# Output and down projections moved to token-major layout with shared stationary operands, plus a new residual, normalisation and store tail

A Trainium2 kernel in Tile, reviewed for correctness before it was run.

## The reference

~~~python
import jax, jax.numpy as jnp
from jax import lax
import numpy as np
D_MODEL = 2048
BATCH = 1
SEQ = 256
DEPTH = 1
CHUNK = 64
D_A = 768
K_A = 31
POOL_WINDOWS = (2, 4, 8, 16)
N_POOL_GROUPS = 4
POOL_GROUP = 128
D_B = N_POOL_GROUPS * POOL_GROUP
D_C = 768
K_C = 3
D_IN = 2 * D_A + D_B + 3 * D_C
N_BRANCH = 3
D_FF = 4 * D_MODEL
EPS = 1e-6
kernel_name = "hybrid_conformer_pool_shortconv_gated"
def rmsnorm(x, g):
    xf = x.astype(jnp.float32)
    y = xf * lax.rsqrt(jnp.mean(xf * xf, axis=-1, keepdims=True) + EPS)
    return (y * g.astype(jnp.float32)).astype(x.dtype)
def layernorm(x, g, b):
    xf = x.astype(jnp.float32)
    mu = jnp.mean(xf, axis=-1, keepdims=True)
    xc = xf - mu
    var = jnp.mean(xc * xc, axis=-1, keepdims=True)
    y = xc * lax.rsqrt(var + EPS) * g.astype(jnp.float32) + b.astype(jnp.float32)
    return y.astype(x.dtype)
def causal_dwconv(u, w):
    k, c = w.shape
    return lax.conv_general_dilated(
        u, w[:, None, :].astype(u.dtype), window_strides=(1,), padding=[(k - 1, 0)],
        dimension_numbers=("NWC", "WIO", "NWC"), feature_group_count=c)
def multiscale_pool(u, w_grp, scale):
    b, s, _ = u.shape
    ug = u.reshape(b, s, N_POOL_GROUPS, POOL_GROUP).astype(jnp.float32)
    cs = jnp.cumsum(ug, axis=1)
    pos = jnp.arange(1, s + 1, dtype=jnp.float32)
    means = []
    for gi, w in enumerate(POOL_WINDOWS):
        c = cs[:, :, gi]
        lag = jnp.pad(c, ((0, 0), (w, 0), (0, 0)))[:, :s]
        cnt = jnp.minimum(pos, float(w))[None, :, None]
        means.append((c - lag) / cnt)
    pooled = (jnp.stack(means, axis=2) - ug).astype(u.dtype)
    mixed = jnp.einsum("bsgc,gcd->bsgd", pooled, w_grp)
    return mixed.reshape(b, s, D_B) * scale
def setup_inputs(seed: int = 0) -> dict:
    key = jax.random.key(seed)
    ks = jax.random.split(key, 24)
    f32 = jnp.float32
    nrm = lambda k, shape, scale: jax.random.normal(k, shape, f32) * scale
    L, D = DEPTH, D_MODEL
    return {
        "x": jax.random.normal(ks[0], (BATCH, SEQ, D), f32),
        "g_mix": 1.0 + nrm(ks[1], (L, D), 0.02),
        "w_in": nrm(ks[2], (L, D, D_IN), D ** -0.5),
        "w_gate": nrm(ks[3], (L, D, N_BRANCH * D), D ** -0.5),
        "b_gate": nrm(ks[4], (L, N_BRANCH * D), 0.01),
        "b_glu": nrm(ks[5], (L, 2 * D_A), 0.01),
        "w_dw_a": nrm(ks[6], (L, K_A, D_A), K_A ** -0.5),
        "b_dw_a": nrm(ks[7], (L, D_A), 0.01),
        "ln_g_a": 1.0 + nrm(ks[8], (L, D_A), 0.02),
        "ln_b_a": nrm(ks[9], (L, D_A), 0.01),
        "w_a_out": nrm(ks[10], (L, D_A, D), D_A ** -0.5),
        "w_pool_grp": nrm(ks[11], (L, N_POOL_GROUPS, POOL_GROUP, POOL_GROUP), POOL_GROUP ** -0.5),
        "pool_scale": 1.0 + nrm(ks[12], (L, D_B), 0.02),
        "w_b_out": nrm(ks[13], (L, D_B, D), D_B ** -0.5),
        "w_dw_c": nrm(ks[14], (L, K_C, D_C), K_C ** -0.5),
        "w_c_out": nrm(ks[15], (L, D_C, D), D_C ** -0.5),
        "w_o": nrm(ks[16], (L, D, D), D ** -0.5),
        "g_mlp": 1.0 + nrm(ks[17], (L, D), 0.02),
        "w_up": nrm(ks[18], (L, D, D_FF), D ** -0.5),
        "w_down": nrm(ks[19], (L, D_FF, D), 0.5 * D_FF ** -0.5),
        "g_final": 1.0 + nrm(ks[20], (D,), 0.02),
    }
def reference(x, g_mix, w_in, w_gate, b_gate, b_glu, w_dw_a, b_dw_a, ln_g_a, ln_b_a, w_a_out,
              w_pool_grp, pool_scale, w_b_out, w_dw_c, w_c_out, w_o, g_mlp, w_up, w_down, g_final):
    b, s, d = x.shape
    for l in range(DEPTH):
        h = rmsnorm(x, g_mix[l])
        z = h @ w_in[l]
        za = z[..., : 2 * D_A] + b_glu[l]
        zb = z[..., 2 * D_A: 2 * D_A + D_B]
        zc = z[..., 2 * D_A + D_B:]
        ua = za[..., :D_A] * jax.nn.sigmoid(za[..., D_A:])
        va = causal_dwconv(ua, w_dw_a[l]) + b_dw_a[l]
        va = jax.nn.silu(layernorm(va, ln_g_a[l], ln_b_a[l]))
        ya = va @ w_a_out[l]
        yb = multiscale_pool(zb, w_pool_grp[l], pool_scale[l]) @ w_b_out[l]
        gb, gc, xv = zc[..., :D_C], zc[..., D_C: 2 * D_C], zc[..., 2 * D_C:]
        yc = (gb * causal_dwconv(gc * xv, w_dw_c[l])) @ w_c_out[l]
        gates = jax.nn.sigmoid(h @ w_gate[l] + b_gate[l]).reshape(b, s, N_BRANCH, d)
        merged = gates[:, :, 0] * ya + gates[:, :, 1] * yb + gates[:, :, 2] * yc
        x = x + merged @ w_o[l]
        h2 = rmsnorm(x, g_mlp[l])
        x = x + jnp.square(jax.nn.relu(h2 @ w_up[l])) @ w_down[l]
    return rmsnorm(x, g_final)
_first_inputs = setup_inputs
def setup_inputs(seed=0):
    import zlib
    import numpy as np
    out = dict(_first_inputs(seed))
    spreads = {}
    factors = {'g_mix': 2.92,
     'b_gate': 22.136,
     'b_glu': 64.0,
     'b_dw_a': 40.641,
     'ln_g_a': 64.0,
     'ln_b_a': 64.0,
     'pool_scale': 33.347,
     'g_mlp': 19.592,
     'g_final': 8.278}
    for name, (base, spread) in spreads.items():
        noise = np.random.default_rng([zlib.crc32(name.encode()), seed]).standard_normal(out[name].shape)
        drawn = base * np.exp(spread * noise) if base else spread * noise
        out[name] = __import__('jax').numpy.asarray(drawn.astype(out[name].dtype))
    for name, factor in factors.items():
        out[name] = (out[name] * factor).astype(out[name].dtype)
    return out
_narrow_inputs = setup_inputs
def setup_inputs(seed=0):
    out = dict(_narrow_inputs(seed))
    wider = {'ln_g_a': 6.17, 'ln_b_a': 12.0, 'pool_scale': 3.31, 'g_final': 3.24}
    for name, times in wider.items():
        mean = out[name].mean()
        out[name] = (mean + times * (out[name] - mean)).astype(out[name].dtype)
    return out
_drawn_inputs = setup_inputs
def setup_inputs(seed=0):
    import zlib
    import numpy as np
    out = dict(_drawn_inputs(seed))
    spreads = {}
    factors = {}
    for name, (base, spread) in spreads.items():
        noise = np.random.default_rng([zlib.crc32(name.encode()), seed]).standard_normal(out[name].shape)
        drawn = base * np.exp(spread * noise) if base else spread * noise
        out[name] = __import__('jax').numpy.asarray(drawn.astype(out[name].dtype))
    for name, factor in factors.items():
        out[name] = (out[name] * factor).astype(out[name].dtype)
    return out
~~~

## The kernel before

This version passed the check below.

~~~python
from contextlib import ExitStack
import concourse.bass as bass
import concourse.tile as tile
from concourse import mybir
from concourse._compat import with_exitstack
F32 = mybir.dt.float32
F32R = mybir.dt.float32r
AF = mybir.ActivationFunctionType
ALU = mybir.AluOpType
P = 128
S = 256
D = 2048
KT = 16
DA = 768
NA = 6
NB = 4
NCB = 6
KA = 31
WINDOWS = (2, 4, 8, 16)
DFF = 8192
NQ = 4
EPS = 1e-6
C_GMLP, C_GFIN = 0, 16
C_BGATE = 32
C_BA = 80
C_BG = 86
C_BDW = 92
C_LNG = 98
C_LNB = 104
C_WDW = 110
C_PSC = C_WDW + NA * KA
C_WDC = C_PSC + NB
C_ID = C_WDC + NCB * 3
NPAR = C_ID + P
T_IN = 0
T_GATE = T_IN + 34
T_O = T_GATE + 48
T_UP = T_O + 16
T_DOWN = T_UP + 64
N_CB = NB + NCB
A_TURN = {(6, 2): 0, (6, 1): 1, (6, 0): 2, (6, -1): 3, (7, 2): 4, (7, 1): 5, (7, 0): 6, (7, -1): 7}
@with_exitstack
def hybrid_trunk(ctx: ExitStack, tc: tile.TileContext, xT, wst, wcb, wa, par_d, wpool_d, outT):
    nc = tc.nc
    const = ctx.enter_context(tc.tile_pool(name="const", bufs=1))
    wraw = ctx.enter_context(tc.tile_pool(name="wraw", bufs=3))
    whi = ctx.enter_context(tc.tile_pool(name="whi", bufs=2))
    wlo = ctx.enter_context(tc.tile_pool(name="wlo", bufs=2))
    actp = ctx.enter_context(tc.tile_pool(name="actp", bufs=1))
    tmp = ctx.enter_context(tc.tile_pool(name="tmp", bufs=2))
    tmp1 = ctx.enter_context(tc.tile_pool(name="tmp1", bufs=1))
    psum = ctx.enter_context(tc.tile_pool(name="psum", bufs=4, space=bass.MemoryType.PSUM))
    par = const.tile([P, NPAR], F32, name="par")
    col_d = const.tile([P, 1], F32, name="col_d")
    col_a = const.tile([P, 1], F32, name="col_a")
    ones_a = const.tile([P, P], F32, name="ones_a")
    ones = const.tile([P, P], F32, name="ones")
    mhalf = const.tile([P, 2], F32, name="mhalf")
    inv = const.tile([P, 16], F32, name="inv")
    R = const.tile([P, S], F32, name="R")
    ssq = const.tile([P, 2, S], F32, name="ssq")
    hact = actp.tile([P, KT, 2 * S], F32R, name="hact")
    yact = actp.tile([P, KT, 2 * S], F32R, name="yact")
    def pcol(c):
        return par[:, c:c + 1]
    def bc2(t):
        return t.unsqueeze(1).to_broadcast([P, 2, S])
    serial = [0]
    fg = [None, None]
    class W:
        def __init__(self, src, nk=KT, parts=1, home=None):
            n = serial[0]
            serial[0] += 1
            self.src = src
            self.raw = wraw.tile([P, KT, P], F32, name=f"raw{n}", tag="raw")
            if home is not None:
                self.hi, self.lo = home
                return
            self.hi = whi.tile([P, KT, P], F32R, name=f"hi{n}", tag="hi")
            self.lo = wlo.tile([P, KT, P], F32R, name=f"lo{n}", tag="lo")
            for i in range(parts):
                self.load(slice(i * nk // parts, (i + 1) * nk // parts))
            parts = max(parts, 2)
            for i in range(parts):
                self.prep(slice(i * nk // parts, (i + 1) * nk // parts))
        def load(self, ks):
            nc.sync.dma_start(self.raw[:, ks], self.src[:, ks])
        def prep(self, ks):
            fg[1] = nc.scalar.copy(self.hi[:, ks], self.raw[:, ks])
            fg[0] = nc.vector.tensor_sub(self.lo[:, ks], self.raw[:, ks], self.hi[:, ks].bitcast(F32))
    def mm_hi(ps, w, act, k, ak, start=False, stop=False):
        nc.tensor.matmul(ps, w.hi[:, k, :], act[:, ak, :], start=start, stop=stop)
    def mm_lo(ps, w, act, k, ak):
        nc.tensor.matmul(ps[:, S:2 * S], w.lo[:, k, :], act[:, ak, 0:S], start=False, stop=False)
    def group(ps, w, act, ks, aks=None):
        aks = aks or ks
        n = len(ks)
        head = max(n - 2, 1)
        for i in range(head):
            mm_hi(ps, w, act, ks[i], aks[i], start=i == 0)
        for i in range(n):
            mm_lo(ps, w, act, ks[i], aks[i])
        for i in range(head, n):
            mm_hi(ps, w, act, ks[i], aks[i], stop=i == n - 1)
    ALLK = list(range(KT))
    def ps_pair(name):
        return psum.tile([P, 2, 2 * S], F32, name=name, tag="ps")
    stream = [(wst[T_IN + i], KT, {2: 4, 3: 2}.get(i, 1)) for i in range(2, 34)]
    for q in range(8):
        for b in (2, 1, 0):
            stream += [(wst[T_GATE + 6 * q + 2 * b + h], KT) for h in range(2)]
            if (q, b) in A_TURN:
                stream.append((wa[A_TURN[q, b]], 2 * NA))
        stream += [(wcb[2 * q + h], N_CB) for h in range(2)]
        if (q, -1) in A_TURN:
            stream.append((wa[A_TURN[q, -1]], 2 * NA))
    stream += [(wst[T_O + j], KT) for j in range(KT)]
    for q in range(NQ):
        stream += [(wst[T_UP + q * KT + j], KT) for j in range(KT)]
        stream += [(wst[T_DOWN + q * KT + j], KT) for j in range(KT)]
    ahead = []
    def next_w():
        while stream and len(ahead) < 2:
            ahead.append(W(*stream.pop(0)))
        return ahead.pop(0)
    def gemm_pair(act, name, mid=None, n=0):
        ps = ps_pair(name)
        for h in range(2):
            group(ps[:, h, :], next_w(), act, ALLK)
            if h == 0:
                if mid:
                    mid()
                pump(n)
        return ps
    def gemm_pair_after(act, name):
        ps = ps_pair(name)
        ws = [next_w() for h in range(2)]
        body, rest = range(KT - 2), range(KT - 2, KT)
        for h in range(2):
            for k in body:
                mm_hi(ps[:, h, :], ws[h], act, k, k, start=k == 0)
            if h == 0:
                for k in body:
                    mm_lo(ps[:, h, :], ws[h], act, k, k)
        for h in range(2):
            for k in (rest if h == 0 else range(KT)):
                mm_lo(ps[:, h, :], ws[h], act, k, k)
            for k in rest:
                mm_hi(ps[:, h, :], ws[h], act, k, k, stop=k == KT - 1)
        return ps
    def settle(ps, name):
        cr = tmp.tile([P, 2, S], F32, name=f"cr_{name}", tag="cr")
        nc.scalar.copy(cr, ps[:, :, S:2 * S])
        zs = tmp.tile([P, 2, S], F32, name=f"zs_{name}", tag="zs")
        nc.vector.tensor_add(zs, ps[:, :, 0:S], cr)
        return zs
    def split(dst, src):
        nc.scalar.copy(dst[..., 0:S], src)
        nc.vector.tensor_sub(dst[..., S:2 * S], src, dst[..., 0:S].bitcast(F32))
    def row_stat(terms, col, power, dst, name):
        st = {}
        def gather():
            ps = st["ps"] = ps_pair(f"rs_{name}")
            for n, t in enumerate(terms):
                for h in range(2):
                    nc.tensor.matmul(ps[:, h, 0:1], t[:, h * P:(h + 1) * P], col, start=n == 0,
                                     stop=n == len(terms) - 1)
            ms = tmp1.tile([P, 2], F32, name=f"ms_{name}", tag="ms")
            nc.vector.tensor_scalar(ms, ps[:, :, 0], EPS, None, ALU.add)
            if power:
                nc.gpsimd.tensor_tensor(ms, ms, mhalf, ALU.pow)
            else:
                nc.vector.reciprocal(ms, ms)
            dg = st["dg"] = tmp1.tile([P, 2, P], F32, name=f"dg_{name}", tag="dg")
            for h in range(2):
                nc.vector.tensor_scalar(dg[:, h, :], par[:, C_ID:C_ID + P], ms[:, h:h + 1], None, ALU.mult)
        def spread():
            r = st["ps"][:, 1, S:2 * S]
            nc.tensor.matmul(r, ones, st["dg"].rearrange("p a b -> p (a b)"), start=True, stop=True)
            if dst is not None:
                nc.scalar.copy(dst, r)
            return r
        return gather, spread
    def fold(t, name):
        o = tmp1.tile([P, S], F32, name=f"fold_{name}", tag="fold")
        nc.vector.tensor_add(o, t[:, 0, :], t[:, 1, :])
        return o
    xstack = ExitStack()
    xpool = xstack.enter_context(tc.tile_pool(name="xpool", bufs=1))
    xg = xpool.tile([P, KT + KT * S], F32, name="xg")
    xraw = xg[:, KT:].rearrange("p (k s) -> p k s", s=S)
    quarters = [yact[:, 4 * i:4 * i + 4, :].rearrange("p a (b m) -> p (a b) m", m=P) for i in range(4)]
    first = [W(wst[T_IN + i], home=quarters[2 * i:2 * i + 2]) for i in range(2)]
    cuts = (0, 2, 4, 8, 12, 16)
    for k0, k1 in zip(cuts, cuts[1:]):
        c0 = 0 if k0 == 0 else KT + k0 * S
        c1 = KT + k1 * S
        nc.sync.dma_start(xg[:, c0:c1], xT[:, c0:c1])
        for w in first:
            w.load(slice(k0, k1))
    nc.vector.memset(ones, 1.0)
    warm = ps_pair("warm")
    for i in range(8):
        nc.tensor.matmul(warm[:, 0, 0:P], ones, ones, start=True, stop=True)
    nc.vector.memset(col_d, 1.0 / D)
    nc.vector.memset(col_a, 1.0 / DA)
    nc.vector.memset(ones_a, 1.0 / DA)
    nc.vector.memset(mhalf, -0.5)
    for i in range(16):
        nc.gpsimd.memset(inv[:, i:i + 1], 1.0 / (i + 1))
    zstack = ExitStack()
    zp = zstack.enter_context(tc.tile_pool(name="zp", bufs=1, side="right"))
    upad = zp.tile([P, NA, KA - 1 + S], F32, name="upad")
    va = zp.tile([P, NA, S], F32, name="va")
    bpad = zp.tile([P, NB, 16 + S], F32, name="bpad")
    cpad = zp.tile([P, NCB, 2 + S], F32, name="cpad")
    cv = zp.tile([P, NCB, S], F32, name="cv")
    wp_hi = zp.tile([P, NB, P], F32R, name="wp_hi")
    wp_lo = zp.tile([P, NB, P], F32R, name="wp_lo")
    nc.gpsimd.memset(upad[:, :, 0:KA - 1], 0.0)
    nc.gpsimd.memset(bpad[:, :, 0:16], 0.0)
    nc.gpsimd.memset(cpad[:, :, 0:2], 0.0)
    ps0 = ps_pair("za0")
    for k0, k1 in zip(cuts, cuts[1:]):
        ks = range(k0, k1)
        for k in ks:
            nc.scalar.activation(hact[:, k, 0:S], xraw[:, k, :], AF.Copy, scale=xg[:, k:k + 1])
            nc.vector.scalar_tensor_tensor(hact[:, k, S:2 * S], xraw[:, k, :], xg[:, k:k + 1],
                                           hact[:, k, 0:S].bitcast(F32), ALU.mult, ALU.subtract)
        for w in first:
            w.prep(slice(k0, k1))
        last = k1 == KT
        for i, w in enumerate(first):
            for k in (ks[:-1] if last else ks):
                mm_hi(ps0[:, i, :], w, hact, k, k, start=k == 0)
        for i, w in enumerate(first):
            for k in ks:
                mm_lo(ps0[:, i, :], w, hact, k, k)
        if last:
            for i, w in enumerate(first):
                mm_hi(ps0[:, i, :], w, hact, KT - 1, KT - 1, stop=True)
    total = {}
    def rms_input():
        with tc.issue_after(fg[0].ins), tc.issue_after(fg[1].ins):
            for c in range(8):
                sq = tmp.tile([P, 2, S], F32, name=f"sq{c}", tag="sq")
                nc.scalar.activation(sq, xraw[:, 2 * c:2 * c + 2, :], AF.Square)
                if c == 0:
                    nc.vector.tensor_copy(ssq, sq)
                else:
                    nc.vector.tensor_add(ssq, ssq, sq)
            total["in"] = fold(ssq, "in")
    def rows(zs):
        nc.vector.tensor_mul(zs, zs, bc2(R))
    bg = []
    def pump(n):
        with tc.issue_after(fg[0].ins):
            for _ in range(min(n, len(bg))):
                f = bg.pop(0)
                if f is None:
                    return
                f()
    late = []
    def run_late():
        for f in [f for n, f in late if n <= 0]:
            f()
        late[:] = [(n - 1, f) for n, f in late if n > 0]
    def conv_ops(i):
        def first():
            nc.vector.tensor_scalar(va[:, i, :], upad[:, i, 0:S], pcol(C_WDW + i * KA), pcol(C_BDW + i),
                                    ALU.mult, ALU.add)
        def step(k):
            nc.vector.scalar_tensor_tensor(va[:, i, :], upad[:, i, k:k + S], pcol(C_WDW + i * KA + k),
                                           va[:, i, :], ALU.mult, ALU.add)
        bg.append(first)
        for k in range(1, KA):
            bg.append(lambda k=k: step(k))
    def evict_a(ps, i):
        zs = settle(ps, f"a{i}")
        rows(zs)
        sg = tmp.tile([P, S], F32, name=f"sg{i}", tag="sq")
        nc.scalar.activation(sg, zs[:, 1, :], AF.Sigmoid, bias=pcol(C_BG + i))
        nc.vector.scalar_tensor_tensor(upad[:, i, KA - 1:], zs[:, 0, :], pcol(C_BA + i), sg, ALU.add, ALU.mult)
        conv_ops(i)
    def chan_sum(src, name):
        t3 = tmp1.tile([P, 2, S], F32, name=f"t3{name}", tag="t3")
        nc.vector.tensor_add(t3, src[:, 0:2, :], src[:, 2:4, :])
        nc.vector.tensor_add(t3, t3, src[:, 4:6, :])
        return t3
    def layernorm_a():
        v2 = upad[:, :, 0:S]
        st = {}
        def mean_sum():
            st["t"] = fold(chan_sum(va, "mu"), "mu")
        def center():
            ps = ps_pair("ps_mu")
            nc.tensor.matmul(ps[:, 0, 0:S], ones_a, st["t"], start=True, stop=True)
            mu = tmp1.tile([P, S], F32, name="mu", tag="mu")
            nc.scalar.copy(mu, ps[:, 0, 0:S])
            for c in range(3):
                s2 = slice(2 * c, 2 * c + 2)
                nc.vector.tensor_sub(va[:, s2, :], va[:, s2, :], bc2(mu))
                nc.scalar.activation(v2[:, s2, :], va[:, s2, :], AF.Square)
        def var_sum():
            t = fold(chan_sum(v2, "var"), "var")
            rs = st["rs"] = tmp1.tile([P, S], F32, name="rs", tag="mu")
            st["g"], st["s"] = row_stat((t,), col_a, True, rs, "ln")
        def fin(c):
            s2 = slice(2 * c, 2 * c + 2)
            nc.vector.tensor_mul(va[:, s2, :], va[:, s2, :], bc2(st["rs"]))
            sg = tmp.tile([P, 2, S], F32, name=f"lsg{c}", tag="sq")
            ln = tmp.tile([P, 2, S], F32, name=f"lln{c}", tag="zs")
            for h in range(2):
                i = 2 * c + h
                nc.scalar.activation(sg[:, h, :], va[:, i, :], AF.Sigmoid, bias=pcol(C_LNB + i), scale=pcol(C_LNG + i))
                nc.scalar.activation(ln[:, h, :], va[:, i, :], AF.Identity, bias=pcol(C_LNB + i), scale=pcol(C_LNG + i))
            nc.vector.tensor_mul(ln, ln, sg)
            split(yact[:, s2, :], ln)
        bg.extend([None, mean_sum, None, center, None, var_sum, None, lambda: st["g"](), None, lambda: st["s"](), None])
        for c in range(3):
            bg.extend([lambda c=c: fin(c), None])
    def evict_b(ps, g0):
        zs = settle(ps, f"b{g0}")
        nc.vector.tensor_mul(bpad[:, g0:g0 + 2, 16:], zs, bc2(R))
        for g in (g0, g0 + 1):
            w = WINDOWS[g]
            src = bpad[:, g, :]
            step = 1
            while step < w:
                dst = tmp.tile([P, 16 + S], F32, name=f"bs{g}_{step}", tag="bs")
                lo = 2 * step - 1
                nc.vector.tensor_add(dst[:, lo:], src[:, lo:], src[:, lo - step:16 + S - step])
                src = dst
                step *= 2
            pl = tmp.tile([P, S], F32, name=f"pl{g}", tag="sq")
            n = w - 1
            nc.vector.tensor_mul(pl[:, 0:n], src[:, 16:16 + n], inv[:, 0:n])
            nc.vector.tensor_sub(pl[:, 0:n], pl[:, 0:n], bpad[:, g, 16:16 + n])
            nc.vector.scalar_tensor_tensor(pl[:, n:], src[:, 16 + n:], 1.0 / w, bpad[:, g, 16 + n:],
                                           ALU.mult, ALU.subtract)
            sp = tmp.tile([P, 2 * S], F32R, name=f"sp{g}", tag="sp")
            split(sp, pl)
            late.append((1, lambda g=g, sp=sp: pool_map(g, sp)))
    def pool_map(g, sp):
            pm = ps_pair(f"pm{g}")[:, 0, 0:S]
            nc.tensor.matmul(pm, wp_hi[:, g, :], sp[:, 0:S], start=True, stop=False)
            nc.tensor.matmul(pm, wp_hi[:, g, :], sp[:, S:2 * S], start=False, stop=False)
            nc.tensor.matmul(pm, wp_lo[:, g, :], sp[:, 0:S], start=False, stop=True)
            mx = tmp.tile([P, S], F32, name=f"mx{g}", tag="sq")
            nc.scalar.activation(mx, pm, AF.Copy, scale=pcol(C_PSC + g))
            split(yact[:, NA + g, :], mx)
    def evict_c(ps, i):
        zs = settle(ps, f"c{i}")
        rows(zs)
        nc.vector.tensor_mul(cpad[:, i, 2:], zs[:, 0, :], zs[:, 1, :])
        nc.vector.tensor_scalar(cv[:, i, :], cpad[:, i, 0:S], pcol(C_WDC + 3 * i), None, ALU.mult)
        for k in (1, 2):
            nc.vector.scalar_tensor_tensor(cv[:, i, :], cpad[:, i, k:k + S], pcol(C_WDC + 3 * i + k), cv[:, i, :],
                                           ALU.mult, ALU.add)
    def evict_gb(ps, i):
        zs = settle(ps, f"gb{i}")
        rows(zs)
        nc.vector.tensor_mul(zs, zs, cv[:, i:i + 2, :])
        split(yact[:, NA + NB + i:NA + NB + i + 2, :], zs)
    while len(ahead) < 2:
        ahead.append(W(*stream.pop(0)))
    nc.sync.dma_start(par, par_d)
    ps1 = gemm_pair(hact, "za1", mid=rms_input)
    r_gather, r_spread = row_stat((total["in"],), col_d, True, R, "in")
    ps2 = gemm_pair(hact, "za2", mid=r_gather)
    r_spread()
    evict_a(ps0, 0)
    evict_a(ps1, 1)
    evict_a(ps2, 2)
    wp_raw = tmp.tile([P, NB, P], F32, name="wp_raw", tag="mg")
    nc.sync.dma_start(wp_raw, wpool_d)
    for i in range(3, NA):
        ps = gemm_pair(hact, f"za{i}", n=3)
        evict_a(ps, i)
        pump(3)
    layernorm_a()
    nc.scalar.copy(wp_hi, wp_raw)
    nc.vector.tensor_sub(wp_lo, wp_raw, wp_hi.bitcast(F32))
    for g in (0, 2):
        ps = gemm_pair(hact, f"zb{g}", mid=run_late, n=1)
        evict_b(ps, g)
        pump(1)
    for i in range(NCB):
        ps = gemm_pair(hact, f"zc{i}", mid=run_late, n=3)
        evict_c(ps, i)
        pump(3)
    for i in range(0, NCB, 2):
        ps = gemm_pair(hact, f"zg{i}", n=3)
        evict_gb(ps, i)
        pump(3)
    xstack.close()
    gstack = ExitStack()
    gp = gstack.enter_context(tc.tile_pool(name="gp", bufs=1))
    ga = gp.tile([P, KT, S], F32, name="ga")
    acc = gp.tile([P, KT, S], F32, name="acc")
    mstack = ExitStack()
    def gate(q, b, dst):
        ps = gemm_pair(hact, f"g{q}_{b}", n=4)
        zs = settle(ps, f"g{q}_{b}")
        rows(zs)
        for h in range(2):
            nc.scalar.activation(dst[:, h, :], zs[:, h, :], AF.Sigmoid, bias=pcol(C_BGATE + 16 * b + 2 * q + h))
        pump(4)
    def out_cb(q, gb, gc):
        ps_c, ps_b = ps_pair(f"yc{q}"), ps_pair(f"yb{q}")
        for h in range(2):
            w = next_w()
            group(ps_c[:, h, :], w, yact, list(range(NCB)), list(range(NA + NB, KT)))
            group(ps_b[:, h, :], w, yact, list(range(NCB, N_CB)), list(range(NA, NA + NB)))
        s2 = acc[:, 2 * q:2 * q + 2, :]
        zs = settle(ps_c, f"yc{q}")
        nc.vector.tensor_mul(s2, zs, gc)
        zs = settle(ps_b, f"yb{q}")
        nc.vector.tensor_mul(zs, zs, gb)
        nc.vector.tensor_add(s2, s2, zs)
    def out_a(q):
        ps = ps_pair(f"ya{q}")
        w = next_w()
        for h in range(2):
            group(ps[:, h, :], w, yact, list(range(h * NA, (h + 1) * NA)), list(range(NA)))
        s2 = acc[:, 2 * q:2 * q + 2, :]
        zs = settle(ps, f"ya{q}")
        nc.vector.tensor_mul(zs, zs, ga[:, 2 * q:2 * q + 2, :])
        nc.vector.tensor_add(zs, s2, zs)
        split(merged[:, 2 * q:2 * q + 2, :], zs)
    for q in range(8):
        if q == 6:
            while bg:
                pump(len(bg))
            zstack.close()
            mp = mstack.enter_context(tc.tile_pool(name="mp", bufs=1, side="right"))
            merged = mp.tile([P, KT, 2 * S], F32R, name="merged")
        gb = tmp1.tile([P, 2, S], F32, name=f"gb{q}", tag="gb")
        gc = tmp1.tile([P, 2, S], F32, name=f"gc{q}", tag="gc")
        for b, dst in ((2, gc), (1, gb), (0, ga[:, 2 * q:2 * q + 2, :])):
            gate(q, b, dst)
            if (q, b) in A_TURN:
                out_a(A_TURN[q, b])
        out_cb(q, gb, gc)
        if (q, -1) in A_TURN:
            out_a(A_TURN[q, -1])
    gstack.close()
    rpool = ctx.enter_context(tc.tile_pool(name="rpool", bufs=1))
    xres = rpool.tile([P, KT, S], F32, name="xres")
    nc.scalar.dma_start(xres.rearrange("p k s -> p (k s)"), xT[:, KT:])
    for j in range(0, KT, 2):
        ps = (gemm_pair_after if j == 0 else gemm_pair)(merged, f"o{j}")
        zs = settle(ps, f"o{j}")
        xs = xres[:, j:j + 2, :]
        nc.vector.tensor_add(xs, xs, zs)
        for h in range(2):
            nc.scalar.activation(hact[:, j + h, 0:S], xres[:, j + h, :], AF.Copy, scale=pcol(C_GMLP + j + h))
            nc.vector.scalar_tensor_tensor(hact[:, j + h, S:2 * S], xres[:, j + h, :], pcol(C_GMLP + j + h),
                                           hact[:, j + h, 0:S].bitcast(F32), ALU.mult, ALU.subtract)
        sq = tmp.tile([P, 2, S], F32, name=f"osq{j}", tag="sq")
        nc.scalar.activation(sq, xs, AF.Square)
        if j == 0:
            nc.vector.tensor_copy(ssq, sq)
        else:
            nc.vector.tensor_add(ssq, ssq, sq)
    for q in range(NQ):
        for j in range(0, KT, 2):
            if q == 0 and j == 2:
                r_gather, r_spread = row_stat((fold(ssq, "mlp"),), col_d, False, R, "mlp")
                ps = gemm_pair(hact, f"u{q}_{j}", mid=r_gather)
                r_spread()
            else:
                ps = gemm_pair(hact, f"u{q}_{j}")
            zs = settle(ps, f"u{q}_{j}")
            av = tmp.tile([P, 2, S], F32, name=f"av{q}_{j}", tag="mg")
            nc.vector.scalar_tensor_tensor(av, zs, 0.0, zs, ALU.max, ALU.mult)
            split(yact[:, j:j + 2, :], av)
        for j in range(0, KT, 2):
            if q == NQ - 1 and j == KT - 2:
                break
            ps = gemm_pair(yact, f"d{q}_{j}")
            zs = settle(ps, f"d{q}_{j}")
            rows(zs)
            xs = xres[:, j:j + 2, :]
            nc.vector.tensor_add(xs, xs, zs)
            if q == NQ - 1:
                sq = tmp.tile([P, 2, S], F32, name=f"fsq{j}", tag="sq")
                nc.scalar.activation(sq, xs, AF.Square)
                if j == 0:
                    nc.vector.tensor_copy(ssq, sq)
                else:
                    nc.vector.tensor_add(ssq, ssq, sq)
                for h in range(2):
                    nc.scalar.activation(xres[:, j + h, :], xres[:, j + h, :], AF.Copy, scale=pcol(C_GFIN + j + h))
    terms = [fold(ssq, "out")]
    for j in (KT - 2, KT - 1):
        ps = ps_pair(f"d_{j}")[:, 0, 0:S]
        w = next_w()
        for i, (wt, a0) in enumerate(((w.hi, 0), (w.lo, 0), (w.hi, S))):
            for k in range(KT):
                nc.tensor.matmul(ps, wt[:, k, :], yact[:, k, a0:a0 + S], start=i == 0 and k == 0,
                                 stop=i == 2 and k == KT - 1)
        zs = tmp.tile([P, S], F32, name=f"zs_{j}", tag="zs")
        nc.vector.tensor_mul(zs, ps, R)
        xs = xres[:, j, :]
        nc.vector.tensor_add(xs, xs, zs)
        sq = tmp.tile([P, S], F32, name=f"fsq{j}", tag="sq")
        nc.scalar.activation(sq, xs, AF.Square)
        if j == KT - 1:
            terms.append(sq)
        else:
            nc.vector.tensor_add(terms[0], terms[0], sq)
        nc.scalar.activation(xs, xs, AF.Copy, scale=pcol(C_GFIN + j))
    gather, spread = row_stat(terms, col_d, True, None, "out")
    gather()
    r3 = spread()
    cuts = (0, 1, 2, 4, 6, 8, 10, 12, 14, 16)
    for i, (k0, k1) in enumerate(zip(cuts, cuts[1:])):
        xs = xres[:, k0:k1, :]
        nc.vector.tensor_mul(xs, xs, r3.unsqueeze(1).to_broadcast([P, k1 - k0, S]))
        (nc.scalar if i % 2 else nc.sync).dma_start(outT[:, k0:k1, :], xs)
    mstack.close()
def kernel(**inputs):
    import numpy as np
    import concourse.bacc as bacc
    from concourse.bass_utils import run_bass_kernel_spmd
    a = {k: np.asarray(v) for k, v in inputs.items()}
    def cols(m):
        kb = m.shape[0] // P
        return m.reshape(kb, P, m.shape[1] // P, P).transpose(2, 1, 0, 3)
    def feat(v):
        return v.reshape(-1, P).T
    w_in = cols(a["w_in"][0])
    na, nb, ncb = NA, NB, NCB
    c0 = 2 * na + nb
    order = []
    for i in range(na):
        order += [i, na + i]
    order += [2 * na + i for i in range(nb)]
    for i in range(ncb):
        order += [c0 + ncb + i, c0 + 2 * ncb + i]
    order += [c0 + i for i in range(ncb)]
    w_gate = cols(a["w_gate"][0])
    gorder = [b * KT + 2 * q + h for q in range(8) for b in range(3) for h in range(2)]
    w_cb = np.ascontiguousarray(cols(np.concatenate([a["w_c_out"][0], a["w_b_out"][0]], axis=0)))
    w_a = cols(a["w_a_out"][0]).reshape(8, 2, P, NA, P).transpose(0, 2, 1, 3, 4)
    w_a = np.ascontiguousarray(w_a.reshape(8, P, 2 * NA, P))
    w_down = a["w_down"][0].reshape(NQ, KT, P, KT, P).transpose(0, 3, 2, 1, 4).reshape(NQ * KT, P, KT, P)
    wst = np.concatenate([w_in[order], w_gate[gorder], cols(a["w_o"][0]), cols(a["w_up"][0]), w_down], axis=0)
    wst = np.ascontiguousarray(wst)
    wdw = a["w_dw_a"][0].reshape(KA, NA, P).transpose(2, 1, 0).reshape(P, NA * KA)
    wdc = a["w_dw_c"][0].reshape(3, NCB, P).transpose(2, 1, 0).reshape(P, NCB * 3)
    par = np.ascontiguousarray(np.concatenate([
        feat(a["g_mlp"][0]), feat(a["g_final"]), feat(a["b_gate"][0]),
        feat(a["b_glu"][0]), feat(a["b_dw_a"][0]), feat(a["ln_g_a"][0]), feat(a["ln_b_a"][0]),
        wdw, feat(a["pool_scale"][0]), wdc, np.eye(P, dtype=np.float32)], axis=1))
    xT = a["x"][0].T.reshape(KT, P, S).transpose(1, 0, 2).reshape(P, KT * S)
    xT = np.ascontiguousarray(np.concatenate([feat(a["g_mix"][0]), xT], axis=1))
    wpool = np.ascontiguousarray(a["w_pool_grp"][0].transpose(1, 0, 2))
    nc = bacc.Bacc("TRN2", target_bir_lowering=False, num_devices=1, dynamic_dma_scratch_size=1024)
    arrays, args = {}, []
    for name, arr in (("xT", xT), ("wst", wst), ("wcb", w_cb), ("wa", w_a), ("par", par), ("wpool", wpool)):
        arrays[name] = arr
        args.append(nc.dram_tensor(name, arr.shape, mybir.dt.from_np(arr.dtype), kind="ExternalInput").ap())
    args.append(nc.dram_tensor("outT", (P, KT, S), F32, kind="ExternalOutput").ap())
    with tile.TileContext(nc) as tc:
        hybrid_trunk(tc, *args)
    r = run_bass_kernel_spmd(nc, [arrays], core_ids=[0])
    o = r.results[0]["outT"]
    return np.ascontiguousarray(o.transpose(1, 0, 2).reshape(D, S).T)[None]
~~~

## The change

The `w_o` and `w_down` products now hold a 128-token activation block stationary and stream 512 weight columns, so one stationary load serves several matmuls. Outputs land with tokens on partitions. The `w_o` residual is then a plain add from PSUM, and the RMS statistics become per-partition scalars taken from `accum_out`. The updated residual is transposed back to channel-major only for the up projection. The last 512 output columns run one token half at a time, so that the first half can be normalised and stored early.

~~~diff
--- before.py
+++ after.py
@@ -19,29 +19,28 @@
 WINDOWS = (2, 4, 8, 16)
 DFF = 8192
 NQ = 4
 EPS = 1e-6
-C_GMLP, C_GFIN = 0, 16
-C_BGATE = 32
-C_BA = 80
-C_BG = 86
-C_BDW = 92
-C_LNG = 98
-C_LNB = 104
-C_WDW = 110
+C_GMLP = 0
+C_BGATE = 16
+C_BA = 64
+C_BG = 70
+C_BDW = 76
+C_LNG = 82
+C_LNB = 88
+C_WDW = 94
 C_PSC = C_WDW + NA * KA
 C_WDC = C_PSC + NB
 C_ID = C_WDC + NCB * 3
 NPAR = C_ID + P
 T_IN = 0
 T_GATE = T_IN + 34
-T_O = T_GATE + 48
-T_UP = T_O + 16
-T_DOWN = T_UP + 64
+T_UP = T_GATE + 48
+REUSE = True
 N_CB = NB + NCB
 A_TURN = {(6, 2): 0, (6, 1): 1, (6, 0): 2, (6, -1): 3, (7, 2): 4, (7, 1): 5, (7, 0): 6, (7, -1): 7}
 @with_exitstack
-def hybrid_trunk(ctx: ExitStack, tc: tile.TileContext, xT, wst, wcb, wa, par_d, wpool_d, outT):
+def hybrid_trunk(ctx: ExitStack, tc: tile.TileContext, xT, xtok_d, wst, wcb, wa, wtok, par_d, wpool_d, gfin_d, out_d):
     nc = tc.nc
     const = ctx.enter_context(tc.tile_pool(name="const", bufs=1))
     wraw = ctx.enter_context(tc.tile_pool(name="wraw", bufs=3))
     whi = ctx.enter_context(tc.tile_pool(name="whi", bufs=2))
@@ -65,8 +64,9 @@
         return par[:, c:c + 1]
     def bc2(t):
         return t.unsqueeze(1).to_broadcast([P, 2, S])
     serial = [0]
+    last_left = [None]
     fg = [None, None]
     class W:
         def __init__(self, src, nk=KT, parts=1, home=None):
             n = serial[0]
@@ -89,8 +89,17 @@
             fg[1] = nc.scalar.copy(self.hi[:, ks], self.raw[:, ks])
             fg[0] = nc.vector.tensor_sub(self.lo[:, ks], self.raw[:, ks], self.hi[:, ks].bitcast(F32))
     def mm_hi(ps, w, act, k, ak, start=False, stop=False):
         nc.tensor.matmul(ps, w.hi[:, k, :], act[:, ak, :], start=start, stop=stop)
+    def mm_moving(ps, left, right, again, start=False, stop=False):
+        if not (again and REUSE):
+            last_left[0] = nc.tensor.matmul(ps, left, right, start=start, stop=stop).ins
+            return
+        i = last_left[0]
+        nc.tensor.add_instruction(mybir.InstMatmult(
+            name=nc.get_next_instruction_name(), engine=i.engine, start_tensor_calc=start, stop_tensor_calc=stop,
+            tile_size=i.tile_size, tile_position=i.tile_position, ldweights=False,
+            ins=[nc.tensor.lower_ap(right), nc.tensor.lower_ap(left)], outs=[nc.tensor.lower_ap(ps)]))
     def mm_lo(ps, w, act, k, ak):
         nc.tensor.matmul(ps[:, S:2 * S], w.lo[:, k, :], act[:, ak, 0:S], start=False, stop=False)
     def group(ps, w, act, ks, aks=None):
         aks = aks or ks
@@ -113,12 +122,12 @@
                 stream.append((wa[A_TURN[q, b]], 2 * NA))
         stream += [(wcb[2 * q + h], N_CB) for h in range(2)]
         if (q, -1) in A_TURN:
             stream.append((wa[A_TURN[q, -1]], 2 * NA))
-    stream += [(wst[T_O + j], KT) for j in range(KT)]
+    stream += [(wtok[j], KT) for j in range(KT)]
     for q in range(NQ):
         stream += [(wst[T_UP + q * KT + j], KT) for j in range(KT)]
-        stream += [(wst[T_DOWN + q * KT + j], KT) for j in range(KT)]
+        stream += [(wtok[KT * (q + 1) + j], KT) for j in range(KT)]
     ahead = []
     def next_w():
         while stream and len(ahead) < 2:
             ahead.append(W(*stream.pop(0)))
@@ -445,81 +454,132 @@
         if (q, -1) in A_TURN:
             out_a(A_TURN[q, -1])
     gstack.close()
     rpool = ctx.enter_context(tc.tile_pool(name="rpool", bufs=1))
-    xres = rpool.tile([P, KT, S], F32, name="xres")
-    nc.scalar.dma_start(xres.rearrange("p k s -> p (k s)"), xT[:, KT:])
-    for j in range(0, KT, 2):
-        ps = (gemm_pair_after if j == 0 else gemm_pair)(merged, f"o{j}")
-        zs = settle(ps, f"o{j}")
-        xs = xres[:, j:j + 2, :]
-        nc.vector.tensor_add(xs, xs, zs)
-        for h in range(2):
-            nc.scalar.activation(hact[:, j + h, 0:S], xres[:, j + h, :], AF.Copy, scale=pcol(C_GMLP + j + h))
-            nc.vector.scalar_tensor_tensor(hact[:, j + h, S:2 * S], xres[:, j + h, :], pcol(C_GMLP + j + h),
-                                           hact[:, j + h, 0:S].bitcast(F32), ALU.mult, ALU.subtract)
-        sq = tmp.tile([P, 2, S], F32, name=f"osq{j}", tag="sq")
-        nc.scalar.activation(sq, xs, AF.Square)
-        if j == 0:
-            nc.vector.tensor_copy(ssq, sq)
-        else:
-            nc.vector.tensor_add(ssq, ssq, sq)
+    xres = rpool.tile([P, 2, D], F32, name="xres")
+    nc.scalar.dma_start(xres, xtok_d)
+    gfin = rpool.tile([P, D], F32, name="gfin")
+    nc.scalar.dma_start(gfin, gfin_d)
+    part = rpool.tile([P, 2, 4], F32, name="part")
+    stat = rpool.tile([P, 2, 2], F32, name="stat")
+    ident = par[:, C_ID:C_ID + P]
+    def fresh_banks(width, name):
+        if width == 1024:
+            return [ps_pair(f"{name}_{t}") for t in range(2)]
+        ps = ps_pair(name)
+        return [ps[:, t:t + 1, :] for t in range(2)]
+    def gemm_tok(act, banks, width, ws=None, tokens=(0, 1)):
+        nk = 2048 // width
+        blocks = [slice(512 * c, 512 * c + 512) for c in range(width // 512)]
+        for s in range(KT // nk):
+            w = ws[s] if ws else next_w()
+            hi = w.hi.rearrange("p a b -> p (a b)").rearrange("p (k n) -> p k n", n=width)
+            lo = w.lo.rearrange("p a b -> p (a b)").rearrange("p (k n) -> p k n", n=width)
+            for i in range(nk):
+                k = s * nk + i
+                for t in tokens:
+                    left = act[:, k, t * P:(t + 1) * P]
+                    for n, (wt, c) in enumerate([(wt, c) for wt in (hi, lo) for c in range(len(blocks))]):
+                        mm_moving(banks[t][:, c, :], left, wt[:, i, blocks[c]], n > 0, start=k == 0 and wt is hi)
+                    left = act[:, k, S + t * P:S + (t + 1) * P]
+                    for c in range(len(blocks)):
+                        mm_moving(banks[t][:, c, :], left, hi[:, i, blocks[c]], c > 0, stop=k == KT - 1)
+    def square_sum(t, cols, i):
+        sq = tmp.tile([P, 512], F32, name=f"sqs{t}_{i}_{cols.start}", tag="sq")
+        nc.scalar.activation(sq, xres[:, t, cols], AF.Square, accum_out=part[:, t, i:i + 1])
+    def mean_square(t, i):
+        nc.vector.tensor_reduce(stat[:, t, i:i + 1], part[:, t, :], mybir.AxisListType.X, ALU.add)
+        nc.vector.tensor_scalar(stat[:, t, i:i + 1], stat[:, t, i:i + 1], 1.0 / D, EPS, ALU.mult, ALU.add)
+    def to_channels(c):
+        tp = ps_pair(f"tp{c}").rearrange("p a b -> p (a b)").rearrange("p (j s) -> p j s", s=S)
+        for jj in range(4):
+            j = 4 * c + jj
+            for t in range(2):
+                nc.tensor.transpose(tp[:, jj, t * P:(t + 1) * P], xres[:, t, j * P:(j + 1) * P], ident)
+        for jj in range(4):
+            j = 4 * c + jj
+            nc.scalar.activation(hact[:, j, 0:S], tp[:, jj, :], AF.Copy, scale=pcol(C_GMLP + j))
+            nc.vector.scalar_tensor_tensor(hact[:, j, S:2 * S], tp[:, jj, :], pcol(C_GMLP + j),
+                                           hact[:, j, 0:S].bitcast(F32), ALU.mult, ALU.subtract)
+    at = 0
+    for width in (1024, 512, 512):
+        banks = fresh_banks(width, f"o{at}")
+        gemm_tok(merged, banks, width)
+        for c in range(width // 512):
+            cols = slice(at, at + 512)
+            for t in range(2):
+                nc.vector.tensor_add(xres[:, t, cols], xres[:, t, cols], banks[t][:, c, :])
+            for t in range(2):
+                square_sum(t, cols, at // 512)
+            if at < 1536:
+                late.append((c, lambda i=at // 512: to_channels(i)))
+            at += 512
+    def gemm_pair_split(act, name, mid):
+        ps = ps_pair(name)
+        ws = [next_w() for h in range(2)]
+        head, rest = range(12), range(12, KT)
+        for h in range(2):
+            for k in head:
+                mm_hi(ps[:, h, :], ws[h], act, k, k, start=k == 0)
+            for k in head:
+                mm_lo(ps[:, h, :], ws[h], act, k, k)
+            if h == 0:
+                mid()
+        for h in range(2):
+            for k in rest:
+                mm_lo(ps[:, h, :], ws[h], act, k, k)
+            for k in rest:
+                mm_hi(ps[:, h, :], ws[h], act, k, k, stop=k == KT - 1)
+        return ps
+    def down_done(banks, width, at, tokens, last):
+        for c in range(width // 512):
+            cols = slice(at + 512 * c, at + 512 * c + 512)
+            for t in tokens:
+                nc.vector.scalar_tensor_tensor(xres[:, t, cols], banks[t][:, c, :], stat[:, t, 0:1],
+                                               xres[:, t, cols], ALU.mult, ALU.add)
+                if last:
+                    square_sum(t, cols, cols.start // 512)
+                    nc.vector.tensor_mul(xres[:, t, cols], xres[:, t, cols], gfin[:, cols])
+    def finish(t):
+        mean_square(t, 1)
+        nc.gpsimd.tensor_tensor(stat[:, t, 1:2], stat[:, t, 1:2], mhalf[:, 0:1], ALU.pow)
+        for i in range(4):
+            cols = slice(512 * i, 512 * i + 512)
+            if i % 2:
+                nc.scalar.activation(xres[:, t, cols], xres[:, t, cols], AF.Copy, scale=stat[:, t, 1:2])
+                nc.scalar.dma_start(out_d[:, t, cols], xres[:, t, cols])
+            else:
+                nc.vector.tensor_scalar(xres[:, t, cols], xres[:, t, cols], stat[:, t, 1:2], None, ALU.mult)
+                nc.sync.dma_start(out_d[:, t, cols], xres[:, t, cols])
     for q in range(NQ):
         for j in range(0, KT, 2):
-            if q == 0 and j == 2:
-                r_gather, r_spread = row_stat((fold(ssq, "mlp"),), col_d, False, R, "mlp")
-                ps = gemm_pair(hact, f"u{q}_{j}", mid=r_gather)
-                r_spread()
+            if q == 0 and j == 0:
+                run_late()
+                run_late()
+                ps = gemm_pair_split(hact, f"u{q}_{j}", lambda: to_channels(3))
+                for t in range(2):
+                    mean_square(t, 0)
+                    nc.vector.reciprocal(stat[:, t, 0:1], stat[:, t, 0:1])
             else:
                 ps = gemm_pair(hact, f"u{q}_{j}")
             zs = settle(ps, f"u{q}_{j}")
             av = tmp.tile([P, 2, S], F32, name=f"av{q}_{j}", tag="mg")
             nc.vector.scalar_tensor_tensor(av, zs, 0.0, zs, ALU.max, ALU.mult)
             split(yact[:, j:j + 2, :], av)
-        for j in range(0, KT, 2):
-            if q == NQ - 1 and j == KT - 2:
-                break
-            ps = gemm_pair(yact, f"d{q}_{j}")
-            zs = settle(ps, f"d{q}_{j}")
-            rows(zs)
-            xs = xres[:, j:j + 2, :]
-            nc.vector.tensor_add(xs, xs, zs)
-            if q == NQ - 1:
-                sq = tmp.tile([P, 2, S], F32, name=f"fsq{j}", tag="sq")
-                nc.scalar.activation(sq, xs, AF.Square)
-                if j == 0:
-                    nc.vector.tensor_copy(ssq, sq)
-                else:
-                    nc.vector.tensor_add(ssq, ssq, sq)
-                for h in range(2):
-                    nc.scalar.activation(xres[:, j + h, :], xres[:, j + h, :], AF.Copy, scale=pcol(C_GFIN + j + h))
-    terms = [fold(ssq, "out")]
-    for j in (KT - 2, KT - 1):
-        ps = ps_pair(f"d_{j}")[:, 0, 0:S]
-        w = next_w()
-        for i, (wt, a0) in enumerate(((w.hi, 0), (w.lo, 0), (w.hi, S))):
-            for k in range(KT):
-                nc.tensor.matmul(ps, wt[:, k, :], yact[:, k, a0:a0 + S], start=i == 0 and k == 0,
-                                 stop=i == 2 and k == KT - 1)
-        zs = tmp.tile([P, S], F32, name=f"zs_{j}", tag="zs")
-        nc.vector.tensor_mul(zs, ps, R)
-        xs = xres[:, j, :]
-        nc.vector.tensor_add(xs, xs, zs)
-        sq = tmp.tile([P, S], F32, name=f"fsq{j}", tag="sq")
-        nc.scalar.activation(sq, xs, AF.Square)
-        if j == KT - 1:
-            terms.append(sq)
-        else:
-            nc.vector.tensor_add(terms[0], terms[0], sq)
-        nc.scalar.activation(xs, xs, AF.Copy, scale=pcol(C_GFIN + j))
-    gather, spread = row_stat(terms, col_d, True, None, "out")
-    gather()
-    r3 = spread()
-    cuts = (0, 1, 2, 4, 6, 8, 10, 12, 14, 16)
-    for i, (k0, k1) in enumerate(zip(cuts, cuts[1:])):
-        xs = xres[:, k0:k1, :]
-        nc.vector.tensor_mul(xs, xs, r3.unsqueeze(1).to_broadcast([P, k1 - k0, S]))
-        (nc.scalar if i % 2 else nc.sync).dma_start(outT[:, k0:k1, :], xs)
+        at = 0
+        for width in (1024, 512, 512) if q == NQ - 1 else (1024, 1024):
+            last = q == NQ - 1
+            banks = fresh_banks(width, f"d{q}_{at}")
+            if last and at == 1536:
+                ws = [next_w() for s in range(4)]
+                for t in range(2):
+                    gemm_tok(yact, banks, width, ws, (t,))
+                    down_done(banks, width, at, (t,), True)
+                    finish(t)
+            else:
+                gemm_tok(yact, banks, width)
+                down_done(banks, width, at, (0, 1), last)
+            at += width
     mstack.close()
 def kernel(**inputs):
     import numpy as np
     import concourse.bacc as bacc
@@ -544,27 +604,41 @@
     gorder = [b * KT + 2 * q + h for q in range(8) for b in range(3) for h in range(2)]
     w_cb = np.ascontiguousarray(cols(np.concatenate([a["w_c_out"][0], a["w_b_out"][0]], axis=0)))
     w_a = cols(a["w_a_out"][0]).reshape(8, 2, P, NA, P).transpose(0, 2, 1, 3, 4)
     w_a = np.ascontiguousarray(w_a.reshape(8, P, 2 * NA, P))
-    w_down = a["w_down"][0].reshape(NQ, KT, P, KT, P).transpose(0, 3, 2, 1, 4).reshape(NQ * KT, P, KT, P)
-    wst = np.concatenate([w_in[order], w_gate[gorder], cols(a["w_o"][0]), cols(a["w_up"][0]), w_down], axis=0)
-    wst = np.ascontiguousarray(wst)
+    wst = np.ascontiguousarray(np.concatenate([w_in[order], w_gate[gorder], cols(a["w_up"][0])], axis=0))
+    def slabs(m, widths):
+        out, at = [], 0
+        for width in widths:
+            nk = 2048 // width
+            s = m[:, at:at + width].reshape(KT // nk, nk, P, width).transpose(0, 2, 1, 3)
+            out.append(s.reshape(KT // nk, P, KT, P))
+            at += width
+        return out
+    w_down = a["w_down"][0].reshape(NQ, D, D)
+    wtok = slabs(a["w_o"][0], (1024, 512, 512))
+    for q in range(NQ):
+        wtok += slabs(w_down[q], (1024, 512, 512) if q == NQ - 1 else (1024, 1024))
+    wtok = np.ascontiguousarray(np.concatenate(wtok, axis=0))
+    xtok = np.ascontiguousarray(a["x"][0].reshape(2, P, D).transpose(1, 0, 2))
+    gfin = np.ascontiguousarray(np.broadcast_to(a["g_final"], (P, D)))
     wdw = a["w_dw_a"][0].reshape(KA, NA, P).transpose(2, 1, 0).reshape(P, NA * KA)
     wdc = a["w_dw_c"][0].reshape(3, NCB, P).transpose(2, 1, 0).reshape(P, NCB * 3)
     par = np.ascontiguousarray(np.concatenate([
-        feat(a["g_mlp"][0]), feat(a["g_final"]), feat(a["b_gate"][0]),
+        feat(a["g_mlp"][0]), feat(a["b_gate"][0]),
         feat(a["b_glu"][0]), feat(a["b_dw_a"][0]), feat(a["ln_g_a"][0]), feat(a["ln_b_a"][0]),
         wdw, feat(a["pool_scale"][0]), wdc, np.eye(P, dtype=np.float32)], axis=1))
     xT = a["x"][0].T.reshape(KT, P, S).transpose(1, 0, 2).reshape(P, KT * S)
     xT = np.ascontiguousarray(np.concatenate([feat(a["g_mix"][0]), xT], axis=1))
     wpool = np.ascontiguousarray(a["w_pool_grp"][0].transpose(1, 0, 2))
     nc = bacc.Bacc("TRN2", target_bir_lowering=False, num_devices=1, dynamic_dma_scratch_size=1024)
     arrays, args = {}, []
-    for name, arr in (("xT", xT), ("wst", wst), ("wcb", w_cb), ("wa", w_a), ("par", par), ("wpool", wpool)):
+    for name, arr in (("xT", xT), ("xtok", xtok), ("wst", wst), ("wcb", w_cb), ("wa", w_a), ("wtok", wtok), ("par", par),
+                      ("wpool", wpool), ("gfin", gfin)):
         arrays[name] = arr
         args.append(nc.dram_tensor(name, arr.shape, mybir.dt.from_np(arr.dtype), kind="ExternalInput").ap())
-    args.append(nc.dram_tensor("outT", (P, KT, S), F32, kind="ExternalOutput").ap())
+    args.append(nc.dram_tensor("out", (P, 2, D), F32, kind="ExternalOutput").ap())
     with tile.TileContext(nc) as tc:
         hybrid_trunk(tc, *args)
     r = run_bass_kernel_spmd(nc, [arrays], core_ids=[0])
-    o = r.results[0]["outT"]
-    return np.ascontiguousarray(o.transpose(1, 0, 2).reshape(D, S).T)[None]
+    o = r.results[0]["out"]
+    return np.ascontiguousarray(o.transpose(1, 0, 2).reshape(S, D))[None]
~~~

## The check

The check is the build for the chip, then a run in the instruction-level simulator with its race detector on. The run must end, and the outputs must be finite and agree with the reference within bounds. The ways it can end:

A. it passes
B. a data race: two accesses to the same memory (SBUF, PSUM or DRAM) that nothing orders, a PSUM bank conflict among them
C. a semaphore race: a wait that different increments can meet, or an increment or clear that is not ordered with a wait and can change what the wait sees
D. deadlock or hang: instructions wait on each other for ever, whether the build finds the cycle, the simulator stops, or the run times out
E. NaN or inf turns up in an output or on the way
F. wrong values: finite, but they differ from the reference by more than the check allows
G. a read of memory that was never written or still holds another tile's data, or an access out of bounds
H. the build refuses the kernel: no space, an operand or instruction that the hardware rules do not allow, or a check of the builder such as low-precision accumulation
I. the chip stops the program with an error

## The review, before the run

**Stationary reuse (least trusted).** `mm_moving` emits `InstMatmult(..., ldweights=False)` for every matmul after the first with the same `left`. Nothing orders it behind its loader except the bank dependency, and that only where it writes the same bank as the loader. In `gemm_tok` the `hi` matmuls can be ready before `lo`, because `prep` writes `hi` on ScalarE and `lo` later on VectorE. Tile may then issue the other token's loader in between.

In steady state this should not arise. A 2048-column slab costs 24 matmuls of 512 columns, about 5.1 us. Its prep is about 2.1 us on each of ScalarE and VectorE, so slabs arrive early.

It does arise at `at == 1536` of the last quarter. After slab 0 is released, slab 2's first `hi` half is ready in about 1 us and its `lo` in about 2.2 us, while token 1 is still working through slab 1. There the outcome depends on whether the reuse form takes its stationary operand from array state or from its operand list. The instruction still lists `nc.tensor.lower_ap(left)`, so an execution by operands is right in any order. An execution by array state would corrupt terms. At width 512 these are only the `lo` corrections, which are small but perhaps visible.

A build refusal of `ldweights=False` with F32R operands is also conceivable.

**Slots.** `ws = [next_w() for s in range(4)]` holds four slabs against `bufs=2` for `hi` and `lo`. Slab 2 needs slab 0's release, which needs token 1's matmuls on slab 0. Those use `ps[:, 1:2, :]`, a different bank from token 0, and read only `yact` and slab 0. They are ready and may pass the blocked token 0 matmuls, so there is no cycle.

In `gemm_pair_split` the third slab waits on slab 0. Slab 0 needs only `to_channels(3)`, which waits on no weight slot.

**PSUM.** Each `ps_pair` is two banks and four slots fill all eight. Width 1024 takes two tiles; width 512 takes one tile with a bank per token. Every accumulator is one full bank, started once by `k == 0 and wt is hi` and stopped on the last low-activation term. No two accumulation groups share a bank. The transposes put four outputs in a bank and accumulate nothing. ScalarE and VectorE reads of `tp` in one bank are serialised by Tile.

**Layouts.** `slabs` gives row `(s, i, p)`, matching `k = s * nk + i` and the `(k n)` view in `gemm_tok`. Slab counts are 8+4+4 or 8+8, always 16, and agree with the `stream` entries and `KT * (q + 1) + j`. `xtok`, `left` and the final `transpose(1, 0, 2).reshape(S, D)` all use token `t*128+p`. The parameter columns move consistently after `C_GFIN` is removed.

**Deferred work.** `late` holds counts 0, 1 and 0, and two `run_late()` calls drain it. Chunks 0 to 2 therefore fill `hact` 0..11 before `head = range(12)`. Chunk 3 fills 12..15 before `rest`. The earlier `pool_map` entries were already drained in the `zc` loop.

**Numerics.** Squared ReLU lets `reciprocal(mean + EPS)` scale the down product, and `stat[:, t, 0:1]` is per token. In the last quarter `square_sum` reads `xres` before the `gfin` multiply. All four `part` columns are written before each `mean_square`. This assumes that `accum_out` overwrites its destination. The three-term split is unchanged.

**Space and operand rules.** `rpool` takes about 24 KiB where `gp` had 32 KiB. The total near the end is about 213 KiB. No VectorE instruction has two PSUM inputs. GpSimd touches only SBUF. The element ranges of the output DMAs do not overlap, and each follows its own scaling instruction.

The slot and layout suspicions close. The reuse form is closed only by its retained operand, so doubt remains there.

A 0.55, B 0.03, C 0.01, D 0.08, E 0.02, F 0.19, G 0.02, H 0.09, I 0.01.

Forecast: A

## The result

The version deadlocked.

~~~text
DeadlockException: Deadlock detected!
Tile hi248_10573 (needed by I-10576, InstTensorCopy from kernel.py::89) is waiting for a slot of tag 'hi' of pool 'whi' (bufs=2); all of that tag's slots are held by hi246_10524, hi247_10565.
If the tiles on a line above must be live at the same time, raise bufs= for their tag or give some of them another tag.
  line 640, in kernel: with tile.TileContext(nc) as tc:
~~~

## The repair

A later version passed the same check. Against the failing version:

~~~diff
--- before.py
+++ after.py
@@ -35,7 +35,7 @@
 T_IN = 0
 T_GATE = T_IN + 34
 T_UP = T_GATE + 48
-REUSE = True
+REUSE = False
 N_CB = NB + NCB
 A_TURN = {(6, 2): 0, (6, 1): 1, (6, 0): 2, (6, -1): 3, (7, 2): 4, (7, 1): 5, (7, 0): 6, (7, -1): 7}
 @with_exitstack
@@ -467,11 +467,11 @@
             return [ps_pair(f"{name}_{t}") for t in range(2)]
         ps = ps_pair(name)
         return [ps[:, t:t + 1, :] for t in range(2)]
-    def gemm_tok(act, banks, width, ws=None, tokens=(0, 1)):
+    def gemm_tok(act, banks, width, slabs=None, tokens=(0, 1), held=None):
         nk = 2048 // width
         blocks = [slice(512 * c, 512 * c + 512) for c in range(width // 512)]
-        for s in range(KT // nk):
-            w = ws[s] if ws else next_w()
+        for s in slabs or range(KT // nk):
+            w = held[s] if held else next_w()
             hi = w.hi.rearrange("p a b -> p (a b)").rearrange("p (k n) -> p k n", n=width)
             lo = w.lo.rearrange("p a b -> p (a b)").rearrange("p (k n) -> p k n", n=width)
             for i in range(nk):
@@ -570,9 +570,10 @@
             last = q == NQ - 1
             banks = fresh_banks(width, f"d{q}_{at}")
             if last and at == 1536:
-                ws = [next_w() for s in range(4)]
+                gemm_tok(yact, banks, width, (0, 1))
+                held = {s: next_w() for s in (2, 3)}
                 for t in range(2):
-                    gemm_tok(yact, banks, width, ws, (t,))
+                    gemm_tok(yact, banks, width, (2, 3), (t,), held)
                     down_done(banks, width, at, (t,), True)
                     finish(t)
             else:
~~~

## Which parts matter

Each of these was run through the same check:

- only the part of the repair at lines 38 to 38 (from `REUSE = True`) of the failing version: deadlocked, as before
- only the part of the repair at lines 470 to 474 (from `def gemm_tok(act, banks, width, ws=None, tokens=(0, 1)):`) of the failing version: was refused by the build ("IndexError: pop from empty list /   line 641, in kernel: hybrid_trunk(tc, *args) /   line 575, in hybrid_trunk: gemm_tok(yact, banks, width, ws, (t,))")
- the repair without its part at lines 573 to 575 (from `ws = [next_w() for s in range(4)]`) of the failing version: was refused by the build ("IndexError: pop from empty list /   line 641, in kernel: hybrid_trunk(tc, *args) /   line 575, in hybrid_trunk: gemm_tok(yact, banks, width, ws, (t,))")

## Why

The fault is the branch for the last 512 columns:

`ws = [next_w() for s in range(4)]`
`gemm_tok(yact, banks, width, ws, (t,))` inside `for t in range(2)`

All four slabs are read once by token half 0 and again by token half 1. So each must stay live from its preparation until token 1 has read it. The pools are `whi` and `wlo` with `bufs=2`.

The tile numbers can be counted. `W` numbers 0 and 1 use `home` and take no `hi` slot. The stream holds 32 + 72 + 16 + 128 = 248 entries, numbered 2 to 249. The last quarter's down slabs are 234 to 249: eight for width 1024, four for the first width 512, and 246 to 249 for the last. So `hi246` and `hi247`, the holders, are slabs 0 and 1 of this branch, and `hi248`, the waiter, is slab 2.

In code order:

1. Slab 246 is prepared during the `next_w` call that returned 245. Then the list builds 247, 248 and 249 before any matmul of the branch. The waiter named by the tool, at kernel.py line 89, is `fg[1] = nc.scalar.copy(self.hi[:, ks], self.raw[:, ks])` for 248. The ids 10565 and 10573 fit two `W` objects made back to back.
2. Token 0 multiplies with 246, 247, 248, 249.
3. Token 1 multiplies with 246, 247, 248, 249.

The copy into 248 needs a slot, so it needs 246 released. The last readers of 246 are token 1's matmuls on slab 0. In code order on the tensor engine those stand behind token 0's matmuls on 248 and 249, which need the copy. If that order is kept, the circle is closed. The holders still have token 1's reads outstanding, so neither slot can be freed.

As the code reads, what cures it is the change to lines 573 to 575 of the failing version together with the new parameters of `gemm_tok` at lines 470 to 474. The first call, `gemm_tok(yact, banks, width, (0, 1))`, runs both token halves over slabs 0 and 1, taking them with `next_w()`. Every reader of 246 and 247 then comes before any matmul on 248 or 249. `held = {s: next_w() for s in (2, 3)}` keeps only two slabs across the token loop, which is exactly what the pool holds. The working set now fits, so this is a cure and not a silenced check.

The two parts need each other. With the new signature alone, the old call passes `ws` as `slabs`, `held` is None, and `next_w()` runs on an empty stream: `IndexError: pop from empty list`. The repair without lines 573 to 575 fails the same way.

`REUSE = False` does not remove the deadlock: that line alone deadlocked as before. The branch repair with `REUSE = True` was not run, so neither that it passes by itself nor that the reuse form is right is settled.

The evidence also does not say why the scheduler left token 1's matmuls on slab 0 behind. They write another PSUM bank and have their data, and no dependency visible in the code holds them. By contrast, `gemm_pair_split`, kept in the passing version, needs ScalarE and VectorE work to go past a preparation that waits for a slot. There, however, no matmul that frees the slot stands behind one that needs the waiting slab.

## On a chip

The build stops, so no program reaches the chip. If the same order were emitted it would hang there too: ScalarE would wait for token 1's matmul, and that matmul would sit behind one waiting for ScalarE. This rests on the code order and on the Trainium skill's "TensorE: Matmul & The Clock Gate", which says that matmuls stay in program order and only weight loads are pulled ahead.

## The review in hindsight

The review found the right place and the right numbers: "holds four slabs against `bufs=2`" and "Slab 2 needs slab 0's release, which needs token 1's matmuls on slab 0." The step that went wrong is the conclusion drawn from them: "They are ready and may pass the blocked token 0 matmuls, so there is no cycle." It showed that no data dependency held token 1's matmuls back, then took it as given that the scheduler would move them ahead of earlier tensor-engine work. That no data dependency is visible in the code does not mean that the reordering happens.

Reading the loop as written shows the danger, though not by itself what the scheduler will do. `for t in range(2)` outside the slab loop keeps all four slabs live through token 0's pass, and with matmuls in code order two slots cannot serve it. The `gemm_pair_split` case, closed in the next lines, has no such matmul order against it and is not a parallel.

The review put its doubt on the `ldweights=False` form instead, and its timing argument there already relied on token 1 running ahead. Setting `REUSE = False` alone still deadlocked. D got 0.08.

## What to carry to other kernels

When a loop is turned so that several prefetched tiles are each read in two passes, count how many must be live from their first write to the last read of the second pass, and compare that with `bufs`. Walk the tensor engine's matmuls in code order. A slot cycle that opens only if later matmuls overtake earlier ones should be counted as a possible deadlock, even when no data dependency of those matmuls is visible in the code. Where the full set does not fit, finish both passes over the early tiles first and hold no more across the passes than the pool has slots, then walk the order again.
